# A change to a kernel

A Trainium2 kernel in raw Bass. Each change is traced through the code before it is run; then its result is given, and at the end why.

## The inputs

From the reference program:

~~~python
D_MODEL = 1024
BATCH = 1
SEQ = 512
DEPTH = 1
CHUNK = 64
S5_WIDTH = 512
S5_GROUP = 16
S5_GROUPS = S5_WIDTH // S5_GROUP
S5_STATE = 64
DT_MIN = 1e-3
DT_MAX = 1e-1
MLA_HEADS = 8
QK_NOPE = 64
QK_ROPE = 32
V_HEAD = 64
Q_LORA = 384
KV_LORA = 256
ROPE_THETA = 10000.0
Q_BLOCK = 128
SGU_WIDTH = 512
SGU_GROUPS = 4
SGU_CHUNK = 128
N_BRANCH = 3
BRANCH_WIDTH = 512
FF_HIDDEN = -(-8 * D_MODEL // (3 * 256)) * 256
DEEPNORM_ALPHA = (2 * DEPTH) ** 0.25
DEEPNORM_BETA = (8 * DEPTH) ** -0.25
LN_EPS = 1e-5
RMS_EPS = 1e-6
NEG_INF = -1e30
IN_WIDTHS = (S5_WIDTH, Q_LORA, KV_LORA, QK_ROPE, SGU_WIDTH, SGU_WIDTH, N_BRANCH * D_MODEL)
IN_OFFSETS = tuple(int(o) for o in np.cumsum(IN_WIDTHS)[:-1])
IN_WIDTH = sum(IN_WIDTHS)
_first_inputs = first_inputs
_narrow_inputs = first_inputs
DEPTH_2 = 2
N_MIXERS = 2
N_ATTN_LAYERS = (DEPTH_2 + 1) // 2
N_MLSTM_LAYERS = DEPTH_2 // 2
DIL_CONFIGS = ((128, 1), (512, 4), (2048, 16))
N_GROUPS = len(DIL_CONFIGS)
ATTN_HEADS = 8
def setup_inputs(seed=0):
    out = dict(first_inputs(seed))
    for name, value in second_inputs(seed + 1).items():
        if name != "x":
            out[name + "_2"] = value
    return out
def setup_inputs(seed=0):
    import zlib
    import numpy as np
    out = dict(_drawn_inputs(seed))
    spreads = {}
    factors = {'s5_b_glu': 8.0,
     'attn_norm_2': 8.0,
     'attn_w_in_2': 8.0,
     'attn_w_out_2': 8.0,
     'mlstm_norm_2': 64.0,
     'mlstm_w_in_2': 64.0,
     'mlstm_conv_w_2': 200.0,
     'mlstm_conv_b_2': 200.0,
     'mlstm_ig_bias_2': 200.0,
     'mlstm_fg_bias_2': 200.0,
     'mlstm_head_gain_2': 200.0,
     'mlstm_w_out_2': 64.0,
     'ffn_norm_2': 8.0,
     'ffn_w_in_2': 8.0,
     'ffn_w_out_2': 8.0}
    for name, (base, spread) in spreads.items():
        noise = np.random.default_rng([zlib.crc32(name.encode()), seed]).standard_normal(out[name].shape)
        drawn = base * np.exp(spread * noise) if base else spread * noise
        out[name] = jnp.asarray(drawn.astype(out[name].dtype))
    for name, factor in factors.items():
        out[name] = (out[name] * factor).astype(out[name].dtype)
    return out
~~~

## The kernel

This version passes the check below. Parts that the changes do not touch are left out, as marked.

~~~python
from contextlib import ExitStack
import numpy as np
import concourse.bass as bass
from concourse import mybir
F32 = mybir.dt.float32
F32R = mybir.dt.float32r
I32 = mybir.dt.int32
ALU = mybir.AluOpType
ACT = mybir.ActivationFunctionType
P = 128
SEQ = 512
TB = SEQ // P
# ... lines 13 to 18 left out
ADA_COLS = 256
# ... lines 20 to 23 left out
ATT_SCALE = float(128) ** -0.5
# ... lines 25 to 36 left out
HEAD_U, MERGE_U = [19, 20], []
# ... lines 38 to 56 left out
FIRST = {"w_proj": 0, "w_glu": 21, "w_mla_v": 18}
_u = len(UNITS)
for _name, _size, _count in RUNS:
    FIRST[_name] = _u
    _u += _count
COLS = {}
# ... lines 63 to 71 left out
RES = {"mix": 0, "ff0": 1, "att": 3, "ff1": 4, "ml": 6, "ff2": 7}
# ... lines 73 to 78 left out
CH = 4
NC = SEQ // CH
H_SPLIT = {"mix": 8, "ff0": 16, "att": 24, "ff1": 32, "ml": 40, "head": 48, "ff2": 56}
ML_AT = [0, 512, 896, 1152]
# ... lines 83 to 98 left out
def two_blocks(nc, t, out):
    ctx = ExitStack()
    with ctx:
        def sb(name, shape, dt=F32):
            return ctx.enter_context(nc.sbuf_tensor(name, shape, dt))
        def bank(name, n=1):
# ... lines 105 to 109 left out
        S = Sems()
# ... lines 111 to 120 left out
        ident = sb("ident", [P, P])
        ones = sb("ones", [P, P])
        rstd = sb("rstd", [P, SEQ])
# ... lines 124 to 128 left out
        ta = sb("ta", [P, SEQ])
        tb = sb("tb", [P, SEQ])
        sq = [sb(f"sq{i}", [P, SEQ]) for i in range(2)]
# ... lines 132 to 138 left out
        def at(kb, name, shape, dt=F32):
            n = 4 * int(np.prod(shape[1:]))
            assert kb * 1024 + n <= ARENA, name
            return nc.alloc_sbuf_tensor_at(name, shape, dt, offset=arena_at + int(kb * 1024))
# ... lines 143 to 192 left out
        m_pt = [sq[1], tb]
        cs_mla = at(110, "cs_mla", [P, SEQ])
        mla_mask = at(112, "mla_mask", [P, SEQ])
        rot_sum = at(114, "rot_sum", [P, P])
        u_hi = at(0, "u_hi", [P, FFH, SEQ], F32R)
        u_lo = at(22, "u_lo", [P, FFH, SEQ], F32R)
        ff_s = at(44, "ff_s", [P, SEQ])
# ... lines 200 to 214 stand in the diff
        ml_h = at(32, "ml_h", [P, KD, SEQ])
        hd_hi = at(32, "hd_hi", [P, KD, SEQ], F32R)
        hd_lo = at(16, "hd_lo", [P, TB, D], F32R)[:].rearrange("p b (k c) -> p k b c", k=KD)
        og = at(48, "og", [P, KD, SEQ])
        ml_r = at(114, "ml_r", [P, 8 * TB])
        g_ig = at(48, "g_ig", [8, SEQ])
# ... lines 221 to 228 left out
        tri = at(71, "tri", [P, P])
# ... lines 230 to 235 left out
        gg = bank("gg", 2)
        g = [gg[:, 0:512], gg[:, 512:1024]]
        babcd = bank("babcd", 4)
        bab, bcd = babcd[:, 0:1024], babcd[:, 1024:2048]
        ba, bb, bc, bd = bab[:, 0:512], bab[:, 512:1024], bcd[:, 0:512], bcd[:, 512:1024]
        be = bank("be")
# ... lines 242 to 247 stand in the diff
        def sum_bank(i):
            return g[0] if i < 6 else (ba, bb)[i - 6]
        def norm_bank(i):
            return g[1] if i < 6 else (bc, bd)[i - 6]
        def by_residue(a):
            return a.rearrange("p (r l) -> p l r", r=4)
        def by_token(a):
            return a.rearrange("p (l r) -> p l r", r=4)
        block = ctx.enter_context(nc.Block())
        def wait(eng, name, value):
            if isinstance(value, int):
                if value > 0:
                    eng.wait_ge(S[name], value)
            else:
                eng.wait_ge(S[name], value)
                if eng is not nc.tensor and eng is not nc.sync:
                    eng.nop(nofuse=True)
# ... lines 265 to 270 left out
        def _(sp):
            def load(name, size, index, u, slot):
                wait(sp, "units_split", u - N_RAW + 1)
                src = t[name][index] if isinstance(index, int) else t[name][bass.ds(index, 1)].rearrange("a p n -> p (a n)")
                sp.dma_start(raw[slot][:, 0:size * P], src).then_inc(S[f"raw_landed{slot}"], 16)
# ... lines 276 to 288 left out
            def load_x(half):
                k = slice(4 * half, 4 * half + 4)
                sp.dma_start(x[:, k, :], t["x"][:, k, :]).then_inc(S[f"x_landed{half}"], 16)
# ... lines 292 to 301 left out
            for u in range(2, len(UNITS)):
                if u == 4:
                    sp.wait_ge(S["h_split"], 8)
# ... lines 305 to 347 left out
        def _(pool):
# ... lines 349 to 353 left out
            def split_unit(size, u, r, w):
# ... lines 355 to 360 left out
                pool.tensor_tensor(lo, a, hi, ALU.subtract).then_inc(S["units_split"], 1)
            def split_at(size, i, per, u):
# ... lines 363 to 367 left out
                pool.tensor_tensor(lo, a, hi, ALU.subtract).then_inc(S["units_split"], 1)
            def low_part(u):
                pool.wait_ge(S["w_high"], u + 1)
                pool.tensor_tensor(w_lo[u % N_SPLIT][:, 0:KD * P], raw[u % N_RAW][:, 0:KD * P], w_hi[u % N_SPLIT][:, 0:KD * P],
                                   ALU.subtract).then_inc(S["units_split"], 1)
# ... lines 373 to 377 left out
            part = [s5_ca[:, 1 + n // 2, n % 2, :, :] for n in range(4)]
# ... lines 379 to 388 left out
            other = rstd[:].rearrange("p (a b) -> p a b", a=16)
            def output_power(n, q):
                re, im = ((20, 14), (23, 24))[n - 1]
                own, cross, op = ((c_re, c_neg, ALU.add), (c_neg, c_re, ALU.subtract))[q]
# ... lines 393 to 420 left out
        def _(pe):
            def cols_mm(dst, slot, kb, xs, k0=0, used=True, split_after=None, between=None):
                for k in range(kb):
                    if split_after is not None:
                        pe.wait_ge(S["h_split"], split_after + k + 1)
                    if between is not None:
                        between(k)
                    blk = slice((k0 + k) * P, (k0 + k + 1) * P)
                    pe.matmul(dst, w_hi[slot][:, blk], xs[0][:, k, :], start=k == 0, stop=False)
                    pe.matmul(dst, w_hi[slot][:, blk], xs[1][:, k, :], start=False, stop=False)
                    mm = pe.matmul(dst, w_lo[slot][:, blk], xs[0][:, k, :], start=False, stop=k == kb - 1)
# ... lines 432 to 439 stand in the diff
                mm = pe.matmul(dst, w_lo[slot][:, blk], xs[0][:, k, :], start=False, stop=k == KD - 1)
                if k == KD - 1:
                    mm.then_inc(S["units_used"], 1)
            def pair_mm(dsts, u0, xs, split_after, order, added=0):
                started = [False, False]
# ... lines 445 to 453 left out
            def rows_mm(slot, ks, width, xs, first, last, nat=nat):
                for j, k in enumerate(ks):
                    blk = slice(j * width, (j + 1) * width)
                    for b in range(TB):
                        tok = slice(b * P, (b + 1) * P)
                        dst = nat[b][:, 0:width]
# ... lines 460 to 464 left out
            def ready(u):
                pe.wait_ge(S["units_split"], u + 1)
# ... lines 467 to 473 left out
            def sum_rows(nth):
                pe.wait_ge(S["sq_added"], nth * 8 + 8)
                pe.matmul(be[:], ones[:], tb[:], start=True, stop=True).then_inc(S["sq_summed"], 1)
# ... lines 477 to 482 left out
            def layer_norm(nth):
                pe.wait_ge(S["x_summed"], nth + 1)
                pe.matmul(bf[:], ones[:], ta[:], start=True, stop=True).then_inc(S["ln_rows"], 1)
# ... lines 486 to 495 left out
            def residual(name, kb, xs, nth, shift=False, lead=None, **first):
                u0 = FIRST[name]
                def first_tile():
                    pe.wait_ge(S["res_added"], nth * 8 + 1)
                    pe.matmul(bf[:], ones[:], x[:, 0, :], start=True, stop=True).then_inc(S["ln_shift"], 1)
                def pair(i):
                    for s in range(2):
                        ready(i * 2 + (u0 + s))
                        wait(pe, "res_added", i * 2 + (nth * 8 + s - 1))
                        cols_mm(g[(u0 + s) % 2], (u0 + s) % 2, kb, xs, **(first if isinstance(i, int) and s == 0 else {}))
                    if shift and isinstance(i, int):
                        first_tile()
                if lead is not None:
                    lead()
                    with pe.Fori(1, 4) as i:
                        pair(i)
                    return
                peeled(pe, 4, pair)
            def feed_forward(n):
                for half, ab in enumerate("ab"):
# ... lines 516 to 519 left out
                    first, second = g[u0 % 2], g[(u0 + 1) % 2]
# ... lines 521 to 551 left out
            def ada_rows(pair):
                rows = (ba, bb)[pair % 2]
                wait(pe, "ada_copied", pair - 1)
                for n in (2 * pair, 2 * pair + 1):
                    pe.wait_ge(S[f"ada_landed{n % 3}"], n // 3 * 16 + 16)
                    half = slice(n % 2 * ADA_COLS, (n % 2 + 1) * ADA_COLS)
# ... lines 558 to 708 left out
            def scores(e):
                b, p = e % 8 // 2, e % 2
                n = (b + 1) * P
                if b == 0:
                    pe.wait_ge(S["mla_q_out"], e // 8 * 2 + p + 1)
                    pe.wait_ge(S["mla_k_out"], e // 8 * 2 + p + 1)
                wait(pe, "mla_pt", e - 1)
                pe.matmul([ba, bb][p][:, 0:n], q_t[p][:, b * P:n], k_t[p][:, 0:n], start=True, stop=True)\
                  .then_inc(S["mla_scores"], 1)
            def turn(e):
                b, p = e % 8 // 2, e % 2
                pe.wait_ge(S["mla_norm"], e + 1)
                for k in range(b + 1):
                    mm = pe.transpose([ba, bb][p][:, k * P:(k + 1) * P], m_p[p][:, k * P:(k + 1) * P], ident[:])
                mm.then_inc(S["mla_turned"], 1)
            def values(e):
                i, b, p = e // 8, e % 8 // 2, e % 2
                if e % 8 == 0:
                    wait(pe, "mla_o", i)
                pe.wait_ge(S["mla_pt"], e + 1)
                for k in range(b + 1):
                    at_col = i * P + 64 * p
                    mm = pe.matmul(be[64 * p:64 * p + 64, b * P:(b + 1) * P], v_mla[:, k, at_col:at_col + 64],
                                   m_pt[p][:, k * P:(k + 1) * P], start=k == 0, stop=k == b)
                mm.then_inc(S["mla_values"], 1)
# ... lines 734 to 747 left out
            def gate_part(m, first, last):
                slot = MERGE_U[m] % 2
# ... lines 750 to 779 left out
            for n in range(4):
# ... lines 781 to 784 left out
                mm = cols_mm(g[n % 2], u % 2, 4, z, 4 * (n % 2), used=n % 2 == 1,
                             between=lambda k: pe.wait_ge(S["z_split"], k + 1))
# ... lines 787 to 827 left out
            residual("w_mix_out", 8, merged, RES["mix"], shift=True, between=lambda k: pe.wait_ge(S["merged"], k + 1))
# ... lines 829 to 831 left out
            def project(h, s):
                u0 = FIRST["w_att"]
                ready(h * 8 + (u0 + s))
                wait(pe, "att_copied", h * 6 + (s - 1))
                cols_mm(g[s % 2], (u0 + s) % 2, 8, (h_hi, h_lo))
            def first_head(s):
                u0 = FIRST["w_att"]
                if s == 0:
                    pair_mm(g, u0, (h_hi, h_lo), H_SPLIT["att"] - 8, by_tile)
# ... lines 841 to 843 left out
                if s == 5:
                    pe.wait_ge(S["att_copied"], 2)
                cols_mm((bf[:], ba, bb, g[1])[s - 2], (u0 + s) % 2, 8, (h_hi, h_lo))
                if s == 3:
                    sum_rows(SQ["att"])
                if s == 5:
                    inverse_columns(3, be)
            def project_values(h):
# ... lines 852 to 908 stand in the diff
            pair_mm((bf[:], g[0]), u0, (h_hi, h_lo), H_SPLIT["ml"] - 8, late_tile, added=RES["ff1"] * 8 + 16)
            sum_rows(SQ["ml"])
            uo = u0 + 17
            def conv_unit(n):
                ready(u0 + CONV_AT[n])
# ... lines 914 to 926 left out
            def head_rows(i):
# ... lines 928 to 935 left out
                pe.matmul(bb if i else bf[:], sel8[:, i, :], g_m[:], start=True, stop=True).then_inc(S["ml_rows"], 1)
            def head_scores(i):
                it, rows = i // 2, slice(64 * (i % 2), 64 * (i % 2) + 64)
# ... lines 939 to 963 left out
            def head_values(i):
                wait(pe, "ml_h_out", i)
                for j in range(4):
                    pe.wait_ge(S["ml_sm"], 4 * i + j + 1 if i else 4)
                    part = sm_t[:, ML_AT[j]:ML_AT[j] + SEQ - j * P]
# ... lines 969 to 997 left out
            def last_heads():
                u0 = FIRST["w_ml_out"]
                def unit(s, first, last):
                    for k in range(first, last):
                        tile_mm(g[(u0 + s) % 2], (u0 + s) % 2, k, (hd_hi, hd_lo), H_SPLIT["head"] - 8)
# ... lines 1003 to 1021 left out
        def _(act):
# ... lines 1023 to 1047 left out
            def products(c):
                for blk in range(4):
                    n = 4 * c + blk
                    to = slice(blk * NC, (blk + 1) * NC)
# ... lines 1052 to 1118 left out
            for u in range(18):
# ... lines 1120 to 1130 left out
                if u == 5:
                    wait(act, "s5_spread", 4)
                    for j in range(4):
                        rows = slice(32 * j, 32 * j + 32)
# ... lines 1135 to 1164 left out
            def expo(e):
                b, p = e % 8 // 2, e % 2
                st = 2 * b + p
                act.wait_ge(S["mla_scored"], e + 1)
                act.activation(m_p[p][:, 0:(b + 1) * P], m_p[p][:, 0:(b + 1) * P], ACT.Exp, scale=-1.0, bias=m_st[:, 0, st:st + 1],
                               accum_out=m_st[:, 1, st:st + 1]).then_inc(S["mla_exp"], 1)
# ... lines 1171 to 1175 left out
            def gate(m):
# ... lines 1177 to 1182 left out
                dst = partial[:, m, :] if m < 8 else sig[m % 2][:]
# ... lines 1184 to 1225 left out
            def squares(nth, start_name, start_value, per_tile=0):
                for k in range(KD):
                    act.wait_ge(S[start_name], start_value + per_tile * k)
                    wait(act, "sq_added", nth * 8 + k - 1)
                    act.activation(sq[k % 2][:], x[:, k, :], ACT.Square).then_inc(S["sq_ready"], 1)
            def deviation(nth, eps):
                wait(act, "sq_summed", nth - 1)
                act.activation(colv[:], be[:, 0:TB], ACT.Sqrt, scale=1.0 / D, bias=eps[:]).then_inc(S["std"], 1)
            def norm_tiles(nth, stage, src):
                wait(act, "ln_var", nth + 1)
                act.activation(colv[:], colv[:], ACT.Sqrt, bias=eps_ln[:]).then_inc(S["std"], 1)
                for k in range(KD):
                    wait(act, "x_normed", nth * 8 + k + 1)
                    wait(act, "h_split", H_SPLIT[stage] - 9 + k)
                    scale, shift = ln_cols[:, 0, k:k + 1], ln_cols[:, 1, k:k + 1]
# ... lines 1241 to 1243 left out
            def next_tiles(nth, start_value, gain, turned=False):
                for k in range(KD):
                    act.wait_ge(S["res_added"], start_value + k)
                    scale = col(cols, COLS[gain] + k)
# ... lines 1248 to 1252 left out
                    else:
                        act.activation(h_hi[:, k, :], x[:, k, :], ACT.Copy, scale=scale).then_inc(S["h_high"], 1)
                    wait(act, "sq_added", nth * 8 + k - 1)
                    act.activation(sq[k % 2][:], x[:, k, :], ACT.Square).then_inc(S["sq_ready"], 1)
            def deviation_rows(nth):
                wait(act, "sq_summed", nth - 1)
                act.activation(rstd[:], be[:], ACT.Sqrt, scale=1.0 / D, bias=eps_rms[:]).then_inc(S["std"], 1)
            def feed_forward(n):
                for half, ab in enumerate("ab"):
# ... lines 1262 to 1267 left out
                    def scaled(i):
# ... lines 1269 to 1271 left out
                        act.activation(ff_s[:], sq[1 if second else 0][:], ACT.Silu).then_inc(S["ff_silu"], 1)
# ... lines 1273 to 1285 left out
            norm_tiles(0, "ff0", xn)
            for k in range(KD):
                act.activation(x[:, k, :], xn[:, k, :], ACT.Identity, scale=ln_cols[:, 2, k:k + 1], bias=ln_cols[:, 3, k:k + 1])
            act.drain()
            act.dma_start(pos_i[:], t["pos"].partition_broadcast(32)).then_inc(S["att_consts"], 16)
# ... lines 1291 to 1297 stand in the diff
                act.drain()
                wait(act, "sq_added", SQ["att"] * 8 + k - 1)
                act.activation(sq[k % 2][:], x[:, k, :], ACT.Square).then_inc(S["sq_ready"], 1)
            deviation_rows(SQ["att"])
            wait(act, "rows_ready", 3)
            act.activation(colv[:], be[:, 0:TB], ACT.Copy)
# ... lines 1304 to 1336 stand in the diff
            next_tiles(SQ["ml"], RES["ff1"] * 8 + 9, "ml_norm", turned=True)
            deviation_rows(SQ["ml"])
            act.dma_start(sel8[:], t["sel8"]).then_inc(S["ml_consts"], 16)
            act.dma_start(tri[:], t["tri"]).then_inc(S["ml_consts"], 16)
            u0 = FIRST["w_ml"]
# ... lines 1342 to 1356 left out
            def values_out(half):
                wait(act, "units_used", u0 + (10, 17)[half])
# ... lines 1359 to 1369 left out
            def head_weights(i):
# ... lines 1371 to 1374 left out
                for j in range(TB):
                    for b in range(j, TB):
                        src = dg[:, b * P:(b + 1) * P] if b == j else r_row[:, b * P:(b + 1) * P]
                        to = ML_AT[j] + (b - j) * P
# ... lines 1379 to 1383 left out
            def head_high(i):
                wait(act, "h_whole", HEAD_WHOLE + i + 1)
                act.activation(hd_hi[:, i, :], whole[i % 2][:], ACT.Copy).then_inc(S["h_high"], 1)
            def head_square(i):
                wait(act, "ml_h_out", i + 1)
                wait(act, "head_summed", i - 1)
                act.activation(sq[i % 2][:], ml_h[:, i, :], ACT.Square).then_inc(S["head_squared"], 1)
            def output_gate(i):
                wait(act, "og_copied", i + 1)
                act.activation(og[:, i, :], og[:, i, :], ACT.Tanh, scale=0.5).then_inc(S["og_sig"], 1)
# ... lines 1394 to 1427 left out
        def _(v):
# ... lines 1429 to 1448 left out
            def tt(dst, a, c, op):
                v.tensor_tensor(dst, a, c, op)
                v.drain()
# ... lines 1452 to 1457 left out
            def first_cols(pair):
                wait(v, "ada_mm", pair + 1)
                scale, shift = slice(8 + 2 * pair, 10 + 2 * pair), slice(2 * pair, 2 * pair + 2)
                bank = (bd, bf)[pair % 2]
# ... lines 1462 to 1466 left out
                v.tensor_tensor(h_lo[:, k, :], (ta, tb)[k % 2][:], h_hi[:, k, :], ALU.subtract).then_inc(S["h_split"], 1)
# ... lines 1468 to 1803 left out
                    v.tensor_tensor(h_lo[:, k, :], (ta, tb)[k % 2][:], h_hi[:, k, :], ALU.subtract).then_inc(S["h_split"], 1)
# ... lines 1805 to 1853 left out
            def score(e):
                b, p = e % 8 // 2, e % 2
                n, st = (b + 1) * P, 2 * b + p
                wait(v, "mla_scores", e + 1)
                wait(v, "mla_turned", e - 1)
                v.tensor_tensor_reduce(m_p[p][:, 0:n], [ba, bb][p][:, 0:n], mla_mask[:, SEQ - n:SEQ],
                                       -MLA_SCALE, 3e38, ALU.add, ALU.min, m_st[:, 0, st:st + 1]).then_inc(S["mla_scored"], 1)
            def norm(e):
                b, p = e % 8 // 2, e % 2
                n, st = (b + 1) * P, 2 * b + p
                wait(v, "mla_exp", e + 1)
                r = m_st[:, 2, st:st + 1]
                v.reciprocal(r, m_st[:, 1, st:st + 1])
                v.drain()
                v.tensor_scalar(m_p[p][:, 0:n], m_p[p][:, 0:n], r, None, ALU.mult).then_inc(S["mla_norm"], 1)
# ... lines 1869 to 1875 left out
            def gated(m):
                k, bank = m % 8, bc if m < 16 else (bc, bd)[m % 2]
# ... lines 1878 to 1890 left out
            def late_out(first, last):
                wait(v, "ada_mm", 4 + last)
                own, bank = slice(16 + 2 * first, 16 + 2 * last), slice(ADA_COLS + 2 * first, ADA_COLS + 2 * last)
# ... lines 1894 to 1944 left out
            def turned(k):
                v.tensor_tensor(by_residue(xn[:, k, :]), by_token(x[:, k, :]), by_token(be[:]), ALU.mult).then_inc(S["x_normed"], 1)
            layer_norm(0, turned, "ff0")
            def rope_phase(k):
                if k == 0:
                    wait(v, "att_consts", 16)
# ... lines 1951 to 1955 left out
                elif k == 2:
                    ts(a0, a1, PI_IN, -PI_IN, ALU.min, ALU.max)
                    ts(a1, a1, np.pi / 2, None, ALU.add)
                    ts(a2, a1, np.pi, -2 * np.pi, ALU.is_gt, ALU.mult)
                elif k == 3:
# ... lines 1961 to 1966 stand in the diff
                    tt(ln_cols[:, 1, :], cols[:, COLS["ln2_b"]:COLS["ln2_b"] + 8], own, ALU.mult)
                elif k == 7:
                    wait(v, "pos_trig", 1)
                    ts(rope_s[:], rope_s[:], cols[0:32, COLS["rot_sign"]:COLS["rot_sign"] + 1], None, ALU.mult)
            feed_forward(0, ada, 40, after=rope_phase, shift=1)
            def scaled_tile(k):
                v.tensor_tensor(x[:, k, :], x[:, k, :], be[:], ALU.mult).then_inc(S["x_normed"], 1)
            layer_norm(1, scaled_tile, "att")
# ... lines 1975 to 2008 stand in the diff
                v.tensor_tensor(lo, be[:], hi, ALU.subtract)
                v.drain().then_inc(S["att_o"], 1)
            def att_two(i):
                for p in range(2):
                    h = i * 2 + p
                    if isinstance(h, int) and h == 0:
                        for s in range(6):
                            projection_out(h, p, s)
# ... lines 2017 to 2035 stand in the diff
            rows_inverse(5)
            u0 = FIRST["w_ml"]
            v.memset(pre[:, 0:3], 0.0)
            wait(v, "units_used", u0 + 1)
            v.tensor_tensor(g_ig[:], bf[0:8, :], rstd[0:8, :], ALU.mult)
            v.tensor_tensor(g_lf[:], bf[32:40, :], rstd[32:40, :], ALU.mult)
            v.drain().then_inc(S["gates_read"], 1)
            def conv(n):
                to = (ta, tb)[n % 2][:]
# ... lines 2045 to 2048 left out
                v.scalar_tensor_tensor(to, g[n % 2], tap(3), rstd[:], ALU.mult, ALU.mult).then_inc(S["conv_in"], 1)
# ... lines 2050 to 2101 left out
            def head_out(i):
                wait(v, "ml_den_read", i + 1)
                tt(ta[:], ta[:], em[i % 2][:], ALU.max)
                v.reciprocal(ta[:], ta[:])
                v.drain()
                v.tensor_tensor(ml_h[:, i, :], be[:], ta[:], ALU.mult)
                v.drain().then_inc(S["ml_h_out"], 1)
            def head_products(i):
# ... lines 2110 to 2112 left out
                for j in range(TB):
                    part = slice(ML_AT[j], ML_AT[j] + SEQ - j * P)
# ... lines 2115 to 2203 left out
        for half, ab in enumerate("ab"):
# ... lines 2205 to 2294 left out
~~~

## The check

Each version is built for the chip and then run in the instruction-level simulator with its race detector on. The run must end, and the outputs must be finite and agree with the reference within bounds. A version can fail by a data race, a semaphore race, a deadlock, NaN or inf, wrong values, a read of memory that it has not written, or a refusal by the build. The simulator fills memory that was never written with NaN and refuses most reads of bytes that still belong to an earlier tile.

## Change 1, to the kernel above

~~~diff
--- before.py
+++ after.py
@@ -200,15 +200,24 @@
         xn = at(46, "xn", [P, KD, SEQ])
         o_hi = at(0, "o_hi", [P, KD, SEQ], F32R)
         o_lo = at(16, "o_lo", [P, KD, SEQ], F32R)
-        att_mask = at(32, "att_mask", [P, 4, 768])
+        pt_nat = at(32, "pt_nat", [P, 7 * P])
+        v_n = [at(36 + 2 * i, f"v_n{i}", [P, TB, P]) for i in range(2)]
+        mask_nat = at(40, "mask_nat", [P, 2 * P])
+        mask_res = at(41, "mask_res", [P, 2 * P])
         qk = [at((44, 83)[i], f"qk{i}", [P, 6, SEQ]) for i in range(2)]
         v_a = [at((56, 74)[i], f"v_a{i}", [P, TB, 384]) for i in range(2)]
-        a_p = [at(62 + 3 * i, f"a_p{i}", [P, 768]) for i in range(2)]
-        a_pt = [at(68 + 3 * i, f"a_pt{i}", [P, 768]) for i in range(2)]
+        p_nat = at(62, "p_nat", [P, TB, 2 * P])
+        p_res = at(66, "p_res", [P, 4, 2 * P])
+        pt_res = at(70, "pt_res", [P, 8 * P])
+        nat_c, nat_s = sq[0][0:32, :], sq[1][0:32, :]
+        sel_in = at(95, "sel_in", [P, P])
+        sel_out = at(95.5, "sel_out", [P, P])
         rope_c, rope_s = at(80, "rope_c", [32, SEQ]), at(112, "rope_s", [32, SEQ])
         a0, a1, a2 = (at(83 + 2 * i, f"phase{i}", [32, SEQ])[:] for i in range(3))
         ra = [ta[0:32, :], tb[0:32, :]]
-        a_st = at(82, "a_st", [P, 12])
+        a_st = at(82, "a_st", [P, 96])
+        swap_y = at(82.5, "swap_y", [P, 2, 32])
+        swap_m = at(82.875, "swap_m", [P, 2, 4])
         pos_i = at(90, "pos_i", [32, SEQ], I32)
         ml_qk = at(0, "ml_qk", [P, KD, SEQ])
         ml_v = at(16, "ml_v", [P, TB, D])
@@ -242,6 +251,12 @@
         bf = bank("bf")
         v_banks = [g[0], g[1], be[:], bf[:]]
         nat = [ba, bb, bc, bd]
+        def nat_scores(b):
+            return (ba, bb)[b // 2][:, b % 2 * 256 + (P if b == 0 else 0):b % 2 * 256 + 256]
+        def nat_part(b):
+            return slice(P if b == 0 else 0, 2 * P)
+        def res_scores(r):
+            return (bc, bd)[r // 2][:, r % 2 * 256:r % 2 * 256 + 256]
         def score_bank(i, j):
             first, second, third = (bc, bd, bb) if i else (g[0], g[1], bf[:])
             return (first, second[:, 0:384], third[:, 0:256], second[:, 384:512])[j]
@@ -432,8 +447,9 @@
                 if used:
                     mm.then_inc(S["units_used"], 1)
                 return mm
-            def tile_mm(dst, slot, k, xs, after):
-                pe.wait_ge(S["h_split"], after + k + 1)
+            def tile_mm(dst, slot, k, xs, after=None):
+                if after is not None:
+                    pe.wait_ge(S["h_split"], after + k + 1)
                 blk = slice(k * P, (k + 1) * P)
                 pe.matmul(dst, w_hi[slot][:, blk], xs[0][:, k, :], start=k == 0, stop=False)
                 pe.matmul(dst, w_hi[slot][:, blk], xs[1][:, k, :], start=False, stop=False)
@@ -852,57 +868,93 @@
                 u0 = FIRST["w_att"]
                 if isinstance(h, int) and h == 0:
                     pe.wait_ge(S["att_copied"], 5)
-                wait(pe, "att_scored", h * 4)
                 wait(pe, "att_pt", h * 4)
                 for s in range(2):
                     ready(h * 8 + (u0 + 6 + s))
                     rows_mm((u0 + 6 + s) % 2, range(4 * s, 4 * s + 4), 384, (h_hi, h_lo), s == 0, s == 1)
-            def scores(a, p, r):
-                if r == 0:
-                    pe.wait_ge(S["att_roped"], a * 6 + 6)
-                    pe.wait_ge(S["att_v_out"], a + 1)
-                wait(pe, "att_scored", a * 4 + r)
-                tok = slice(r * P, (r + 1) * P)
-                pe.matmul(ba, qk[p][:, 0, tok], qk[p][:, 1, :], start=True, stop=True)
-                pe.matmul(bb[:, 0:P], qk[p][:, 2, tok], qk[p][:, 3, tok], start=True, stop=True)
-                pe.matmul(bb[:, P:2 * P], qk[p][:, 4, tok], qk[p][:, 5, tok], start=True, stop=True)\
-                  .then_inc(S["att_scores"], 1)
-            def turn(a, r):
-                pe.wait_ge(S["att_norm"], a * 4 + (r + 1))
-                wait(pe, "att_pt", a * 4 + r)
-                for k in range(6):
-                    mm = pe.transpose(bcd[:, k * P:(k + 1) * P], a_p[r % 2][:, k * P:(k + 1) * P], ident[:])
-                mm.then_inc(S["att_turned"], 1)
-            def values(a, p, r):
-                pe.wait_ge(S["att_pt"], a * 4 + (r + 1))
-                if r == 0:
-                    wait(pe, "att_o", a)
-                for k in range(6):
-                    v = v_a[p][:, k, 0:P] if k < 4 else v_a[p][:, r, (k - 3) * P:(k - 2) * P]
-                    mm = pe.matmul(be[:, r * P:(r + 1) * P], v, a_pt[r % 2][:, k * P:(k + 1) * P], start=k == 0, stop=k == 5)
+            def att_scores(a, p):
+                pe.wait_ge(S["att_roped"], a * 6 + 6)
+                pe.wait_ge(S["att_v_out"], a + 1)
+                for b in range(TB):
+                    mm = pe.matmul(nat_scores(b), qk[p][:, 0, b * P:(b + 1) * P], qk[p][:, 1, max(b - 1, 0) * P:(b + 1) * P],
+                                   start=True, stop=True)
+                mm.then_inc(S["att_scores"], 1)
+                for r in range(4):
+                    tok = slice(r * P, (r + 1) * P)
+                    for n in range(2):
+                        mm = pe.matmul(res_scores(r)[:, n * P:(n + 1) * P], qk[p][:, 2 * n + 2, tok], qk[p][:, 2 * n + 3, tok],
+                                       start=True, stop=True)
+                mm.then_inc(S["att_scores"], 1)
+            def att_swap(a):
+                pe.wait_ge(S["att_expand"], a + 1)
+                y = swap_y[:, 0, :].rearrange("p (x r) -> p x r", x=8)
+                for b in range(TB):
+                    rows = slice(32 * b, 32 * b + 32)
+                    pe.matmul(bf[rows, 0:8], sel_in[:, rows], y[:, b:8:4, :], start=True, stop=True)
+                pe.matmul(bf[:, 8:40], sel_out[:], swap_y[:, 1, :], start=True, stop=True).then_inc(S["att_swapped"], 1)
+            def att_turn(a):
+                for bank, first, last in ((ba, 0, 4), (bb, 4, 7)):
+                    pe.wait_ge(S["att_norm"], a * 8 + last // 2 + 1 - last // 7)
+                    for n in range(first, last):
+                        b, half = (n + 1) // 2, (n + 1) % 2
+                        mm = pe.transpose(bank[:, (n - first) * P:(n - first + 1) * P], p_nat[:, b, half * P:(half + 1) * P], ident[:])
+                    mm.then_inc(S["att_turned"], 1)
+                for q, bank in enumerate((bc, bd)):
+                    pe.wait_ge(S["att_norm"], a * 8 + (2 * q + 6))
+                    for n in range(4):
+                        r, half = 2 * q + n // 2, n % 2
+                        mm = pe.transpose(bank[:, n * P:(n + 1) * P], p_res[:, r, half * P:(half + 1) * P], ident[:])
+                    mm.then_inc(S["att_turned"], 1)
+            def att_values(a, p):
+                wait(pe, "att_o", a)
+                pe.wait_ge(S["att_pt"], a * 4 + 4)
+                pe.wait_ge(S["v_turned"], a * 64 + 64)
+                for r in range(4):
+                    for n in range(2):
+                        pe.matmul(be[:, r * P:(r + 1) * P], v_a[p][:, r, (n + 1) * P:(n + 2) * P], pt_res[:, (2 * r + n) * P:(2 * r + n + 1) * P],
+                                  start=r == 0 and n == 0, stop=False, skip_group_check=True)
+                for n in range(7):
+                    b, half = (n + 1) // 2, (n + 1) % 2
+                    mm = pe.matmul(by_residue(be[:])[:, 32 * b:32 * b + 32, :], v_n[p][:, b - 1 + half, :], pt_nat[:, n * P:(n + 1) * P],
+                                   start=False, stop=n == 6, skip_group_check=True)
                 mm.then_inc(S["att_values"], 1)
-            def att_step(a, p, s):
-                if 1 < s < 6:
-                    values(a, p, s - 2)
-                if s < 4:
-                    scores(a, p, s)
-                if 0 < s < 5:
-                    turn(a, s - 1)
+            def att_step(a, p, s, at_step):
+                if s == at_step:
+                    att_scores(a, p)
+                if s == at_step + 1:
+                    att_swap(a)
+                if s == at_step + 3:
+                    att_turn(a)
+                if s == at_step + 4:
+                    att_values(a, p)
             def att_two(i):
                 for p in range(2):
                     h = i * 2 + p
                     for s in range(6):
                         if isinstance(h, int) and h == 0:
                             first_head(s)
-                        else:
-                            project(h, s)
-                        if not (isinstance(h, int) and h == 0):
-                            att_step(h - 1, 1 - p, s)
+                            continue
+                        project(h, s)
+                        att_step(h - 1, 1 - p, s, int(isinstance(h, int)))
                     project_values(h)
             peeled(pe, 4, att_two)
-            for s in range(6):
-                att_step(7, 1, s)
-            residual("w_att_out", 8, (o_hi, o_lo), RES["att"], between=lambda k: pe.wait_ge(S["att_o"], k + 1))
+            def last_head():
+                u0 = FIRST["w_att_out"]
+                def unit(s, first, last):
+                    ready(u0 + s)
+                    for k in range(first, last):
+                        pe.wait_ge(S["att_o"], k + 1)
+                        tile_mm(g[(u0 + s) % 2], (u0 + s) % 2, k, (o_hi, o_lo))
+                pe.wait_ge(S["att_copied"], 48)
+                att_scores(7, 1)
+                unit(0, 0, 7)
+                att_swap(7)
+                unit(1, 0, 7)
+                att_turn(7)
+                att_values(7, 1)
+                unit(0, 7, 8)
+                unit(1, 7, 8)
+            residual("w_att_out", 8, (o_hi, o_lo), RES["att"], lead=last_head)
             feed_forward(1)
             u0 = FIRST["w_ml"]
             pe.wait_ge(S["res_added"], RES["ff1"] * 8 + 15)
@@ -1291,7 +1343,9 @@
             feed_forward(0)
             squares(SQ["ln1"], "ln_centred", 9, 1)
             norm_tiles(1, "att", x)
-            act.dma_start(att_mask[:], t["att_mask"]).then_inc(S["att_consts"], 16)
+            act.dma_start(mask_nat[:, 0:P], t["tri"]).then_inc(S["att_consts"], 16)
+            act.dma_start(mask_nat[:, P:2 * P], t["att_mask"][:, 0, 512:640]).then_inc(S["att_consts"], 16)
+            act.dma_start(mask_res[:], t["att_mask"][:, 0, 512:768]).then_inc(S["att_consts"], 16)
             for k in range(KD):
                 act.activation(x[:, k, :], x[:, k, :], ACT.Identity, scale=col(cols, COLS["ln2_g"] + k),
                                bias=col(cols, COLS["ln2_b"] + k))
@@ -1304,33 +1358,41 @@
             act.drain()
             def copy_values(h, p):
                 wait(act, "units_used", h * 8 + (FIRST["w_att"] + 8))
-                wait(act, "att_values", h * 4 - 4)
+                wait(act, "att_values", h - 1)
                 for b in range(TB):
                     act.activation(v_a[p][:, b, :], nat[b][:, 0:384], ACT.Copy, scale=colv[:, b:b + 1])
                 act.drain().then_inc(S["att_v_out"], 1)
-            def expo(a, r):
-                wait(act, "att_scored", a * 4 + (r + 1))
-                act.activation(a_p[r % 2][:], a_p[r % 2][:], ACT.Exp, scale=-1.0, bias=a_st[:, r:r + 1],
-                               accum_out=a_st[:, 4 + r:5 + r]).then_inc(S["att_exp"], 1)
-            def turned(a, r):
-                wait(act, "att_turned", a * 4 + (r + 1))
-                wait(act, "att_values", a * 4 + (r - 1))
-                act.activation(a_pt[r % 2][:], bcd[:, 0:768], ACT.Copy).then_inc(S["att_pt"], 1)
-            def att_step(a, s):
-                if s < 4:
-                    expo(a, s)
-                if 0 < s < 5:
-                    turned(a, s - 1)
+                wait(act, "att_v_out", h + 1)
+                for b in range(TB):
+                    act.dma_start(v_n[p][:, b, :], v_a[p][32 * b:32 * b + 32, :, 0:P]).then_inc(S["v_turned"], 16)
+            def expo(a):
+                for n in range(8):
+                    part = p_nat[:, n, nat_part(n)] if n < 4 else p_res[:, n - 4, :]
+                    m = n + n // 4 * 4
+                    wait(act, "att_scored", a * 8 + (n + 1))
+                    act.activation(part, part, ACT.Exp, scale=-1.0, bias=a_st[:, m:m + 1],
+                                   accum_out=a_st[:, m + 4:m + 5]).then_inc(S["att_exp"], 1)
+            def shifts(a):
+                wait(act, "att_shift", a + 1)
+                act.activation(a_st[:, 40:56], a_st[:, 40:56], ACT.Exp).then_inc(S["att_fexp"], 1)
+            def turned(a):
+                wait(act, "att_values", a)
+                for n, bank in enumerate((ba, bb[:, 0:3 * P], bc, bd)):
+                    to = (pt_nat[:, 0:4 * P], pt_nat[:, 4 * P:7 * P], pt_res[:, 0:4 * P], pt_res[:, 4 * P:8 * P])[n]
+                    wait(act, "att_turned", a * 4 + (n + 1))
+                    act.activation(to, bank, ACT.Copy).then_inc(S["att_pt"], 1)
+            def att_head(a):
+                expo(a)
+                shifts(a)
+                turned(a)
             def att_two(i):
                 for p in range(2):
                     h = i * 2 + p
-                    for s in range(6):
-                        if not (isinstance(h, int) and h == 0):
-                            att_step(h - 1, s)
+                    if not (isinstance(h, int) and h == 0):
+                        att_head(h - 1)
                     copy_values(h, p)
             peeled(act, 4, att_two)
-            for s in range(6):
-                att_step(7, s)
+            att_head(7)
             next_tiles(SQ["ff1"], RES["att"] * 8 + 1, "ff1_norm")
             deviation_rows(SQ["ff1"])
             feed_forward(1)
@@ -1961,6 +2023,26 @@
                     tt(a1, a1, a2, ALU.add)
                     ts(a1, a1, PI_IN, -PI_IN, ALU.min, ALU.max)
                     v.drain().then_inc(S["pos_phase"], 1)
+                elif k == 4:
+                    digit, place = ta[:, 0:32], ta[:, 32:64]
+                    tt(digit, ident[:, 0:P:4], ident[:, 1:P:4], ALU.add)
+                    tt(place, ident[:, 0:32], ident[:, 32:64], ALU.add)
+                    for n in (2, 3):
+                        tt(digit, digit, ident[:, n:P:4], ALU.add)
+                        tt(place, place, ident[:, 32 * n:32 * n + 32], ALU.add)
+                    v.tensor_copy(sel_in[:].rearrange("p (b m) -> p b m", b=4), digit.unsqueeze(1).to_broadcast([P, 4, 32]))
+                    v.tensor_copy(sel_out[:].rearrange("p (m r) -> p m r", r=4), place.unsqueeze(2).to_broadcast([P, 32, 4]))
+                    v.memset(swap_m[:, 1, :], 0.0)
+                    v.drain()
+                    for b in range(4):
+                        v.memset(swap_m[32 * b:32 * b + 32, 1, b:b + 1], 1.0)
+                    v.drain()
+                elif k == 6:
+                    fold = ta[:, 64:128]
+                    tt(fold, ident[:, 0:64], ident[:, 64:128], ALU.add)
+                    for n in (32, 16, 8):
+                        tt(fold[:, 0:n], fold[:, 0:n], fold[:, n:2 * n], ALU.add)
+                    tt(swap_m[:, 0, :], fold[:, 0:4], fold[:, 4:8], ALU.add)
                 elif k == 5:
                     own = cols[:, COLS["att_norm"]:COLS["att_norm"] + 8]
                     tt(ln_cols[:, 0, :], cols[:, COLS["ln2_g"]:COLS["ln2_g"] + 8], own, ALU.mult)
@@ -1975,34 +2057,78 @@
             for k in range(KD):
                 add_square(SQ["att"], k)
             rows_inverse(3)
-            wait(v, "att_consts", 32)
+            wait(v, "att_consts", 64)
+            v.tensor_copy(by_token(nat_c), by_residue(rope_c[:]))
+            v.tensor_copy(by_token(nat_s), by_residue(rope_s[:]))
+            v.drain()
             def projection_out(h, p, s):
                 wait(v, "units_used", h * 8 + (FIRST["w_att"] + s + 1))
                 bank = (g[0], g[1], bf[:], ba, bb, g[1])[s] if isinstance(h, int) and h == 0 else g[s % 2]
-                v.tensor_tensor(qk[p][:, s, :], bank, rstd[:], ALU.mult)
+                if s < 2:
+                    v.tensor_tensor(by_token(qk[p][:, s, :]), by_residue(bank), by_residue(rstd[:]), ALU.mult)
+                else:
+                    v.tensor_tensor(qk[p][:, s, :], bank, rstd[:], ALU.mult)
                 v.drain().then_inc(S["att_copied"], 1)
             def rotate(h, p, s):
                 q = qk[p][0:32, s, :]
+                cosine, sine = (nat_c, nat_s) if s < 2 else (rope_c[:], rope_s[:])
                 v.stream_shuffle(ra[0], q, SWAP16)
-                v.tensor_tensor(ra[1], q, rope_c[:], ALU.mult)
-                v.drain()
-                v.tensor_tensor(ra[0], ra[0], rope_s[:], ALU.mult)
+                v.tensor_tensor(ra[1], q, cosine, ALU.mult)
+                v.drain()
+                v.tensor_tensor(ra[0], ra[0], sine, ALU.mult)
                 v.drain()
                 v.tensor_tensor(q, ra[0], ra[1], ALU.add)
                 v.drain().then_inc(S["att_roped"], 1)
-            def score(a, r):
-                wait(v, "att_scores", a * 4 + (r + 1))
-                wait(v, "att_turned", a * 4 + (r - 1))
-                v.tensor_tensor_reduce(a_p[r % 2][:], bab[:, 0:768], att_mask[:, r, :], -ATT_SCALE, 3e38, ALU.add,
-                                       ALU.min, a_st[:, r:r + 1]).then_inc(S["att_scored"], 1)
-            def norm(a, r):
-                wait(v, "att_exp", a * 4 + (r + 1))
-                v.reciprocal(a_st[:, 8 + r:9 + r], a_st[:, 4 + r:5 + r])
-                v.drain()
-                v.tensor_scalar(a_p[r % 2][:], a_p[r % 2][:], a_st[:, 8 + r:9 + r], None, ALU.mult)\
-                 .then_inc(S["att_norm"], 1)
+            def score(a):
+                wait(v, "att_turned", a * 4)
+                for n in range(8):
+                    if n % 4 == 0:
+                        wait(v, "att_scores", a * 2 + (n // 4 + 1))
+                    out, bank, mask = ((p_nat[:, n, nat_part(n)], nat_scores(n), mask_nat[:, nat_part(n)]) if n < 4
+                                       else (p_res[:, n - 4, :], res_scores(n - 4), mask_res[:]))
+                    m = n + n // 4 * 4
+                    v.tensor_tensor_reduce(out, bank, mask, -ATT_SCALE, 3e38, ALU.add, ALU.min, a_st[:, m:m + 1])\
+                     .then_inc(S["att_scored"], 1)
+            def swap_in(a):
+                wait(v, "att_exp", a * 8 + 8)
+                for e in range(2):
+                    v.tensor_tensor(swap_y[:, e, :].rearrange("p (x y) -> p x y", x=8),
+                                    a_st[:, 8 * e:8 * e + 8].unsqueeze(2).to_broadcast([P, 8, 4]),
+                                    swap_m[:, e, :].unsqueeze(1).to_broadcast([P, 8, 4]), ALU.mult)
+                v.drain().then_inc(S["att_expand"], 1)
+            def halves(first):
+                return a_st[:, first:first + 16].rearrange("p (e s n) -> p e s n", e=2, s=2)
+            def eight(first):
+                return a_st[:, first:first + 8].rearrange("p (e n) -> p e n", e=2)
+            def swap_out(a):
+                wait(v, "att_swapped", a + 1)
+                v.tensor_copy(a_st[:, 24:32], bf[:, 0:8])
+                picked = swap_y[:, 1, :].rearrange("p (s r b) -> p s r b", s=2, r=4)
+                for n in range(2):
+                    v.tensor_tensor(picked[:, n, :, :], bf[:, 8 + 16 * n:24 + 16 * n].rearrange("p (r b) -> p r b", r=4),
+                                    swap_m[:, 0, :].unsqueeze(2).to_broadcast([P, 4, 4]), ALU.mult)
+                v.drain()
+                tt(picked[:, :, 0:2, :], picked[:, :, 0:2, :], picked[:, :, 2:4, :], ALU.add)
+                tt(a_st[:, 16:24].rearrange("p (s b) -> p s b", s=2), picked[:, :, 0, :], picked[:, :, 1, :], ALU.add)
+                own, other, top = halves(0)[:, :, 0, :], halves(16)[:, :, 0, :], eight(32)
+                tt(top, own, other, ALU.min)
+                v.tensor_tensor(eight(40), top, own, ALU.subtract)
+                v.tensor_tensor(eight(48), top, other, ALU.subtract)
+                v.drain().then_inc(S["att_shift"], 1)
+            def factors(a):
+                wait(v, "att_fexp", a + 1)
+                v.tensor_tensor(eight(56), eight(40), halves(0)[:, :, 1, :], ALU.mult)
+                tt(eight(64), eight(48), halves(16)[:, :, 1, :], ALU.mult)
+                tt(eight(64), eight(56), eight(64), ALU.add)
+                v.reciprocal(a_st[:, 64:72], a_st[:, 64:72])
+                v.drain()
+                tt(a_st[:, 72:80], a_st[:, 40:48], a_st[:, 64:72], ALU.mult)
+            def norm(a):
+                for n in range(8):
+                    part = p_nat[:, n, nat_part(n)] if n < 4 else p_res[:, n - 4, :]
+                    v.tensor_scalar(part, part, a_st[:, 72 + n:73 + n], None, ALU.mult).then_inc(S["att_norm"], 1)
             def head_out(a):
-                wait(v, "att_values", a * 4 + 4)
+                wait(v, "att_values", a + 1)
                 hi, lo = (pick(o, a) for o in (o_hi, o_lo))
                 v.tensor_copy(hi, be[:])
                 v.drain()
@@ -2017,19 +2143,29 @@
                         for s in range(6):
                             rotate(h, p, s)
                         continue
+                    a, at_step = h - 1, int(isinstance(h, int))
                     for s in range(6):
-                        if s < 4:
-                            score(h - 1, s)
+                        if s == at_step + 1:
+                            swap_in(a)
+                            rotate(h, p, s - 1)
                         projection_out(h, p, s)
-                        if s < 4:
-                            norm(h - 1, s)
+                        if s == at_step:
+                            score(a)
+                            continue
+                        if s == at_step + 1:
+                            swap_out(a)
+                        if s == at_step + 2:
+                            norm(a)
                         rotate(h, p, s)
-                    if not (isinstance(h, int) and h == 0):
-                        head_out(h - 1)
+                        if s == at_step + 1:
+                            factors(a)
+                    head_out(a)
             peeled(v, 4, att_two)
-            for r in range(4):
-                score(7, r)
-                norm(7, r)
+            score(7)
+            swap_in(7)
+            swap_out(7)
+            factors(7)
+            norm(7)
             head_out(7)
             residual("w_att_out", RES["att"], one_col, 0, squares=SQ["ff1"], stage="ff1")
             feed_forward(1, one_col, 0, nth=4, squares=SQ["ml"], stage="ml")
~~~

### Trace

1. The diff in order.
- Arena: `att_mask`, `a_p`, `a_pt` go. `pt_nat`, `v_n`, `mask_nat`, `mask_res`, `p_nat`, `p_res`, `pt_res`, `sel_in`, `sel_out`, `swap_y`, `swap_m` come. `a_st` grows to 96 columns, and `nat_c`/`nat_s` alias `sq`.
- PSUM views: natural scores in `ba`/`bb`, residue scores in `bc`/`bd`.
- `tile_mm` gets an optional wait.
- PE: per-head scores, statistics swap through `bf`, seven plus eight transposes, values into `be`, and a `lead` for `w_att_out`.
- ACT: three mask DMAs, `v_n` DMAs on `v_turned`, eight exps, one small exp, four copies per head.
- DVE: constants in `rope_phase`, natural-order q/k for s < 2, then `score`, `swap_in`, `swap_out`, `factors`, `norm` per head.

2. Arena, in KiB. `pt_nat` is 3584 B, 32 to 35.5. `v_n` is 36 to 40, the masks 40 to 42, `qk0` 44 to 56, `v_a0` 56 to 62. `p_nat` is 62 to 66, `p_res` 66 to 70, `pt_res` 70 to 74, `v_a1` 74 to 80, `rope_c` 80 to 82. `a_st` is 384 B to 82.375, `swap_y` 82.5 to 82.75, `swap_m` 82.875 plus 32 B, `qk1` 83 to 95, and the selectors 95 to 96. None of these overlap.

3. Constants. `digit` sums four stride-4 columns of `ident`, giving p//4 == m. `place` gives p%32 == m. The fold 128→64→32→16→8→4 gives p%4 == y. The `swap_m[32*b:...]` memsets start at legal partitions. These use `ta` as scratch inside the `after` hook; whether `ta` holds a running sum there depends on left-out lines. The values of `tri` and its diagonal are left out as well, so the band mask cannot be settled.

4. q/k order. `by_token` maps (l,r) to 4l+r and `by_residue` maps it to 128r+l, so the s < 2 copy puts token 4l+r in natural order. `nat_c`/`nat_s` use the same mapping. Can ACT overwrite `sq`? Its next printed use is `next_tiles(SQ["ff1"])` behind `res_added`, which DVE produces after the last rotation. Closed.

5. Value DMAs. For block b the source is 32 partitions × 4 residues × 128 columns, and the target 128 partitions × 128. Row 4m+r receives residue r, l = 32b+m, which is the natural token. Four DMAs give 64 increments per head, and PE waits `a*64 + 64`. Can head a+1's DMAs fill that count early, the hazard the Trainium skill's DMA page names for shared semaphores? `copy_values(a+1)` waits for `units_used` from `project_values(a+1)`, which PE issues after its own wait for head a. Closed. Reuse of `v_a[p]` and `v_n[p]` at head h waits `att_values >= h-1`, which covers head h-2. Closed.

6. Scores and PSUM. `att_scores` waits `att_v_out >= a+1`, so ACT has read `nat`. DVE reads `ba`/`bb` after the first increment while PE fills `bc`/`bd`, different banks. `score` waits `att_turned >= 4a`, so `p_nat` and `p_res` are free. Closed.

7. Statistics. Columns for n = 0..3 are 0..3 and 4..7; for n = 4..7 they are 8..11 and 12..15. `swap_in` waits `8a+8`. `y[:, b:8:4, :]` picks blocks (b, b+4), giving eight columns in each quadrant of `bf`. The last matmul writes `bf[:, 8:40]` with `start=True`; the Trainium skill's PSUM page says this clears bits, not data, so columns 0..7 survive. `swap_out` waits `att_swapped` and drains between dependent operations. `factors` waits `att_fexp`, and its last `tt` drains before `norm` reads columns 72..79. Closed.

8. `norm` against `att_turn`. DVE runs n = 0..7, each `v.tensor_scalar(part, part, ...).then_inc(S["att_norm"], 1)`. So `8a+1` means block 0 is normalised, `8a+3` means blocks 0, 1 and 2, and `8a+4` is the first count that includes block 3.
PE waits `a * 8 + last // 2 + 1 - last // 7`.
- `(ba, 0, 4)`: 4//2 + 1 - 0 = 3. n = 0..3 read (b,half) = (0,1), (1,0), (1,1), (2,0). Highest block 2, count 3: correct.
- `(bb, 4, 7)`: 7//2 = 3, and 3 + 1 - 1 = 3. n = 4, 5, 6 read (2,1), (3,0), (3,1). Highest block 3 needs 4, and the wait asks for 3.
Head 0: PE passes both waits at 3. Head 6: both at 51, with block 3 done at 52. Head 7: both at 59, with block 3 done at 60.

9. Does anything else order DVE's write of `p_nat[:, 3, :]` before the PE read? Between the two waits PE has only the four transposes into `ba` and its own increment of `att_turned`. The waits for 6 and 8 (`2 * q + 6`) come after the `bb` transposes. `att_swap` and `project` waited for earlier DVE work: `att_expand`, and `att_copied` from projection steps before `norm`. In `norm`, the in-place scaling of block 3 follows the increment that frees PE. In-order DVE issue gives PE no completion guarantee; the Trainium skill's overview says engines run in parallel unless a semaphore is placed between them. The read of `p_nat[:, 3, 0:256]` is therefore unordered with its rewrite, for every head. A read that lands early takes unnormalised exponentials.

10. The residue half: q = 0 waits 6 and reads r = 0, 1 (norm indices 4, 5); q = 1 waits 8 and reads r = 2, 3. Both are right, so the fault is confined to the second natural group.

11. Values. `be` takes one `start=True` on its first matmul, and later columns find clear bits or add. The natural parts write l = 32b..32b+31 across the four residues, strided in one bank, matching token 4m+r. `v_n[p][:, b - 1 + half, :]` picks the previous or own block. `att_pt >= 4a+4` covers all four copies. Sound.

12. Progress. With h = 1, `at_step` is 1 on PE and DVE, and values fall at s = 5. In the loop it is 0, and values fall at s = 4. DVE runs `swap_in` before `projection_out` at the step after which PE runs `att_swap`, so neither waits in a circle. At the tail, `unit(0, 0, 7)` needs `att_o >= 7`, from heads 0..6 only, and the eighth tile comes after `att_values(7, 1)`. No deadlock is visible.

13. Weighing. The mask constants, `ta` in the hook and the builder's view of differing DMA shapes rest on unseen lines. The missing count in step 8 is plain in printed lines and holds on every schedule as a missing order: PE may read block 3 of `p_nat` after three norms while DVE is rewriting it. The race detector should report it at the first head, before outputs are compared. Forecast: a data race on `p_nat`.

Verdict before the run: it fails with a data race (chance of passing: 4 in 100).

### Result

The version failed with a data race.

~~~text
RaceCondition: Single-core race (core 0)
READ(p_nat_141) without proper synchronization with prior op WRITE(p_nat_141) which is DVE instruction #825, but this READ is only synchronized with DVE instructions through #824.
Prior Instruction I-12912 : DVE TensorScalarPtr out=[dt.float32@p_nat_141_set+768:[[1024, 128], [1, 256]]] in=[dt.float32@p_nat_141_set+768:[[1024, 128], [1, 256]], dt.float32@a_st_151_set+75:[[96, 128], [1, 1]]] op0=AluOpType.mult reverse0=False op1=AluOpType.bypass reverse1=False apply_transpose=False is_tensor_scalar_addr=False is_scalar_tensor_tensor=False is_tensor_tensor_scan=False negate_second_output=False  update:S[att_norm]++1
Current Instruction I-6270 :  PE Matmult out=[dt.float32@babcd_set+640:[[2048, 128], [1, 128]]] in=[dt.float32@ident_set:[[128, 128], [1, 128]], dt.float32@p_nat_141_set+768:[[1024, 128], [1, 128]]] start_tensor_calc=True stop_tensor_calc=True is_transpose=True tile_size=(128, 128) tile_position=(0, 0) 
~~~

## Trying a fix

Steps 8 and 9 found this fault. PE's I-6270 reads `p_nat` at column 768, block 3, into `babcd` column 640, which is transpose n = 5. DVE's I-12912, #825, is norm 3 with factor column 75; PE's wait covers only #824. Group `bb` needs count 4.

~~~diff
--- before.py
+++ after.py
@@ -895,5 +895,5 @@
             def att_turn(a):
                 for bank, first, last in ((ba, 0, 4), (bb, 4, 7)):
-                    pe.wait_ge(S["att_norm"], a * 8 + last // 2 + 1 - last // 7)
+                    pe.wait_ge(S["att_norm"], a * 8 + last // 2 + 1)
                     for n in range(first, last):
                         b, half = (n + 1) // 2, (n + 1) % 2
~~~

The waits become 3 for `last` = 4 and 4 for `last` = 7, so block 3 is normalised before either transpose reads it. The later waits for 6 and 8 already require more from the same `norm`, so no deadlock is added. What remains is what this race may have hidden: the scratch use of `ta` in `rope_phase`, the mask constants and the strided writes into `be`. These weigh moderately, and a pass is more likely than not. Chance of passing: 77 in 100.

The patched version passed the check.

The pass confirms the count of 4 for the `bb` group in the simulator; the patched version was not run on a chip. The patch cures the fault. It gives up one small overlap: transpose n = 4 reads only block 2, and it now also waits for block 3. A second wait placed before n = 5 would keep that overlap. The `ba` group still waits for 3.

## Why change 1 failed

The deciding rule comes from the code's counts and from the Trainium skill's overview: engines run in parallel unless a semaphore lies between them. Before the change, `turn` waited for `a * 4 + (r + 1)`, one norm for each residue, so all six transposes read a part already counted. A chip is exposed too. PE may transpose block 3 unnormalised or half scaled; how often it would lose that race was not run.

The trace in hindsight. The forecast was right. Step 8 decided it by counting both waits, and step 9 excluded any other ordering before the `bb` transposes. The message confirms block 3 and the second `bb` transpose; it does not name the head, so the first-head claim stays likely. The patched version differs only in this wait, so the doubts of steps 3 and 13 over `ta`, the mask constants and the DMA shapes did not fail the check. The simulator pass says nothing about them on a chip. No second fault was named.

To carry over. When a wait value is a formula over unequal groups, such as 4 and 3 transposes, evaluate it for each group. Where the blocks are numbered from 0 and each adds one increment in that order, the wait must be at least one more than the highest block that the group reads, on top of the count of earlier heads.
